# A change to a kernel

A Trainium2 kernel in raw Bass. Each change is traced through the code before it is run; then its result is given, and at the end why.

## The inputs

From the reference program:

~~~python
D_MODEL = 1024
BATCH = 1
SEQ = 1024
DEPTH = 1
CHUNK = 64
HEAD_DIM = 64
RWKV_WIDTH = D_MODEL // 2
RWKV_HEADS = RWKV_WIDTH // HEAD_DIM
ATTN_WIDTH = D_MODEL - RWKV_WIDTH
ATTN_HEADS = ATTN_WIDTH // HEAD_DIM
KV_HEADS = 2
GQA_GROUP = ATTN_HEADS // KV_HEADS
KV_WIDTH = KV_HEADS * HEAD_DIM
WINDOW = 128
WINDOW_CHUNKS = WINDOW // CHUNK
DECAY_LORA = 64
AAA_LORA = 64
GATE_LORA = 128
D_FF = -(-8 * D_MODEL // (3 * 256)) * 256
NORM_EPS = 1e-6
GN_EPS = 64e-5
L2_EPS = 1e-12
NEG_INF = -1e30
RWKV_IN_WIDTH = 3 * RWKV_WIDTH + DECAY_LORA + AAA_LORA + GATE_LORA
IN_WIDTH = RWKV_IN_WIDTH + ATTN_WIDTH + 2 * KV_WIDTH
kernel_name = "hybrid_rwkv7_swa_sink_alibi_block"
_drawn_inputs = setup_inputs
def setup_inputs(seed: int = 0) -> dict:
    key = jax.random.key(seed)
    ks = jax.random.split(key, 24)
    nrm = lambda k, shape, s: jax.random.normal(k, shape, jnp.float32) * s
    L = DEPTH
    return {
        "x": nrm(ks[0], (BATCH, SEQ, D_MODEL), 1.0),
        "norm_mix_g": 1.0 + nrm(ks[1], (L, D_MODEL), 0.02),
        "w_in": nrm(ks[2], (L, D_MODEL, IN_WIDTH), D_MODEL ** -0.5),
        "mu_shift": jax.random.uniform(ks[3], (L, RWKV_IN_WIDTH), jnp.float32),
        "w0": nrm(ks[4], (L, RWKV_WIDTH), 0.5),
        "w_up": nrm(ks[5], (L, DECAY_LORA, RWKV_WIDTH), DECAY_LORA ** -0.5),
        "a0": nrm(ks[6], (L, RWKV_WIDTH), 0.5),
        "a_up": nrm(ks[7], (L, AAA_LORA, RWKV_WIDTH), AAA_LORA ** -0.5),
        "g_up": nrm(ks[8], (L, GATE_LORA, RWKV_WIDTH), GATE_LORA ** -0.5),
        "k_k": 0.85 + nrm(ks[9], (L, RWKV_WIDTH), 0.05),
        "k_a": 1.0 + nrm(ks[10], (L, RWKV_WIDTH), 0.05),
        "r_k": nrm(ks[11], (L, RWKV_HEADS, HEAD_DIM), 0.1),
        "gn_g": 1.0 + nrm(ks[12], (L, RWKV_WIDTH), 0.02),
        "gn_b": nrm(ks[13], (L, RWKV_WIDTH), 0.02),
        "sinks": nrm(ks[14], (L, ATTN_HEADS), 1.0),
        "w_out": nrm(ks[15], (L, D_MODEL, D_MODEL), D_MODEL ** -0.5),
        "norm_ffn_g": 1.0 + nrm(ks[16], (L, D_MODEL), 0.02),
        "w_gate_up": nrm(ks[17], (L, D_MODEL, 2 * D_FF), D_MODEL ** -0.5),
        "w_down": nrm(ks[18], (L, D_FF, D_MODEL), D_FF ** -0.5),
        "norm_final_g": 1.0 + nrm(ks[19], (D_MODEL,), 0.02),
    }
def setup_inputs(seed=0):
    import zlib
    import numpy as np
    out = dict(_drawn_inputs(seed))
    spreads = {}
    factors = {'norm_mix_g': 3.053,
     'k_k': 36.311,
     'gn_g': 21.847,
     'gn_b': 21.98,
     'sinks': 25.272,
     'norm_ffn_g': 4.128,
     'norm_final_g': 8.056}
    for name, (base, spread) in spreads.items():
        noise = np.random.default_rng([zlib.crc32(name.encode()), seed]).standard_normal(out[name].shape)
        drawn = base * np.exp(spread * noise) if base else spread * noise
        out[name] = __import__('jax').numpy.asarray(drawn.astype(out[name].dtype))
    for name, factor in factors.items():
        out[name] = (out[name] * factor).astype(out[name].dtype)
    return out
~~~

## The kernel

This version passes the check below. Parts that the changes do not touch are left out, as marked.

~~~python
from contextlib import ExitStack
import numpy as np
import concourse.bass as bass
from concourse import mybir
ALU = mybir.AluOpType
ACT = mybir.ActivationFunctionType
AX_X = mybir.AxisListType.X
F32 = mybir.dt.float32
F32R = mybir.dt.float32r
U32 = mybir.dt.uint32
P = 128
T = 1024
D = 1024
NT = T // P
KD = D // P
HD = 64
H = 8
NP = H // 2
W = H * HD
NRW = 14
NAT = 6
NIN = NRW + NAT
FF = 2816
HALF = 512
GROUPS = [6, 6, 5, 5]
BAND = 192
# ... lines 27 to 29 left out
L2_EPS = 1e-12
NEG = -1e30
LEVELS = [1, 2, 4, 8, 16, 32, 64]
C_ID, C_CUM, C_UP, C_M1T, C_LEV, C_BLK, C_ONE, C_PAIR, C_END = np.cumsum([0, P, 2 * P, 2 * P, P, P * 6, P, P, 4]).tolist()
R_MU, R_A0, R_KK, R_KA, R_RK, R_GG, R_GB, R_N1, R_N2, R_END = np.cumsum(
# ... lines 35 to 61 left out
def hybrid_block(nc, x, norm_mix_g, w_in, mu_shift, w0, w_up, a0, a_up, g_up, k_k, k_a, r_k, gn_g, gn_b,
                 sinks, w_out, norm_ffn_g, w_gate_up, w_down, norm_final_g, consts, bias_in, out):
    root = ExitStack()
    def sem(name):
        return root.enter_context(nc.semaphore(name))
    BASE = (nc.sbuf_base + 31) // 32 * 32
    K = 1024
    def at(name, kb, shape, dt=F32):
        return nc.alloc_sbuf_tensor_at(name, shape, dt, offset=BASE + int(kb * K))
# ... lines 71 to 74 left out
    sg_dram = nc.dram_tensor("sg_scratch", (T, W), F32, kind="Internal").ap()
    v_dram = nc.dram_tensor("v_scratch", (T, W), F32, kind="Internal").ap()
    with root:
        bank = [root.enter_context(nc.psum_tensor(f"bank{b}", [P, HALF], F32)) for b in range(8)]
        full = [sem(f"bank_full{b}") for b in range(8)]
        free = [sem(f"bank_free{b}") for b in range(8)]
        class Jobs:
            base = [0] * 8
            def __init__(self, table, ahead=()):
                table = list(table) + list(ahead)
                self.bank_of, self.nth, self.per = dict(table), {}, [0] * 8
                for job, b in table:
                    self.nth[job] = self.per[b]
                    self.per[b] += 1
                self.start = list(Jobs.base)
                for _, b in ahead:
                    self.start[b] += 1
            def end(self, tiles):
                for b in range(8):
                    Jobs.base[b] += self.per[b] * tiles
            def before(self, job, t):
                b = self.bank_of[job]
                return t * self.per[b] + (self.start[b] + self.nth[job])
            def claim(self, pe, job, t):
                b = self.bank_of[job]
                pe.wait_ge(free[b], self.before(job, t))
                return bank[b]
            def done(self, mm, job):
                mm.then_inc(full[self.bank_of[job]], 1)
            def result(self, eng, job, t):
                b = self.bank_of[job]
                eng.wait_ge(full[b], self.before(job, t) + 1)
                return bank[b]
            def emptied(self, eng, job, t):
                eng.wait_ge(free[self.bank_of[job]], self.before(job, t) + 1)
            def read(self, ins, job):
                ins.then_inc(free[self.bank_of[job]], 1)
        class Order:
            def __init__(self, eng, name):
                self.eng, self.sem, self.n, self.turn, self.per = eng, sem(name), 0, 0, 0
            def __call__(self, ins):
                ins.then_inc(self.sem, 1)
                self.n += 1
                self.eng.wait_ge(self.sem, self.turn + self.n)
# ... lines 119 to 126 left out
        cst = at("cst", 0, [P, C_END])
        par = at("par", 7.0625, [P, R_END])
        small = at("small", 7.375, [P, 128])
        omka = small[:, 40:40 + NP]
        rn = small[:, 64:128]
        ident = cst[:, C_ID:C_ID + P]
# ... lines 133 to 135 left out
        rT, kT, vT = rkv[:, 0:4, :], rkv[:, 4:8, :], rkv[:, 8:12, :]
        hhi, hlo = at("hhi", 56, [P, KD, T], F32R), at("hlo", 88, [P, KD, T], F32R)
        wg = at("wg", 120, [P, 2, T])
        att = at("att", 128, [P, NP, T])
        vt = at("vt", 144, [P, NT + 1, P])
# ... lines 141 to 143 left out
        vpad = at("vpad", 176, [P, HD + T + HD])
        xin = at("xin", 188.5, [P, 3, D])
        kk2 = at("kk2", 188.5, [P, 2, HD + T])
        qst = at("qst", 197, [P, H, P])
        rsb = at("rsb", 201, [P, T])
        dg = at("dg", 205, [P, P])
# ... lines 150 to 167 stand in the diff
        NB = at("NB", 96, [P, H, 2, P])
        KB = at("KB", 104, [P, H, 2, P])
        X = at("X", 112, [P, H, P])
        XT = at("XT", 116, [P, H, P])
        Ts = at("Ts", 120, [P, H, P])
        alpha, rho, beta, kappa = (at(n, 124 + 2 * i, [P, NP, P]) for i, n in enumerate(("alpha", "rho", "beta", "kappa")))
        ein, einv, eex = (at(n, 132 + 2 * i, [P, NP, P]) for i, n in enumerate(("ein", "einv", "eex")))
        bt, kt_, rs_, us_ = (at(n, 138 + 2 * i, [P, W]) for i, n in enumerate(("bt", "kt", "rs", "us")))
        S, Sn = at("S", 146, [P, NP, P]), at("Sn", 148, [P, NP, P])
# ... lines 177 to 196 left out
        class Ring:
            def __init__(self, tag, kb):
# ... lines 199 to 202 left out
                self.landed = [sem(f"{tag}_landed{s}") for s in range(2)]
                self.hi_ready = sem(f"{tag}_hi")
                self.lo_ready = sem(f"{tag}_lo")
        class Layer:
# ... lines 207 to 211 left out
            def load(self, sp, s, turn, column, rows=0, first=False):
                if not first:
                    sp.wait_ge(self.ring.lo_ready, 2 * turn + (2 * self.t0 + s - 1))
                sp.dma_start(self.ring.raw[:, s, 0:self.kt, :], self.view[:, rows:rows + self.kt, bass.ds(column, P)]
                             ).then_inc(self.ring.landed[s], 16)
            def split_hi(self, act, s, turn, first=False):
                act.wait_ge(self.ring.landed[s], 16 * turn + (16 * self.t0 + 16))
                if not first:
                    act.wait_ge(full[2 * s + 1], self.J.before(f"{s}1", turn))
                act.activation(self.ring.hi[:, s, 0:self.kt, :], self.ring.raw[:, s, 0:self.kt, :], ACT.Copy
                               ).then_inc(self.ring.hi_ready, 1)
            def split_lo(self, dve, s, turn):
                dve.wait_ge(self.ring.hi_ready, 2 * turn + (2 * self.t0 + s + 1))
# ... lines 225 to 231 stand in the diff
                    c = slice(half * HALF, half * HALF + HALF)
                    n, i = 3 * self.kt, 0
                    for k in range(self.kt):
                        if ready is not None and half == 0:
                            ready(k)
                        for wpart, apart in ((self.ring.hi, ahi), (self.ring.hi, alo), (self.ring.lo, ahi)):
# ... lines 238 to 243 stand in the diff
                    c = slice(half * HALF, half * HALF + HALF)
                    for i, (wpart, apart) in enumerate(((self.ring.hi, ahi), (self.ring.hi, alo), (self.ring.lo, ahi))):
                        mm = pe.matmul(o[:, :], wpart[:, s, k, :], apart[:, k, c], start=k == 0 and i == 0,
                                       stop=k == self.kt - 1 and i == 2)
                    return mm
# ... lines 249 to 263 left out
        def row(ap):
            return ap.rearrange("p a n -> p (a n)")
        s_cst, s_cst2, s_par = sem("s_cst"), sem("s_cst2"), sem("s_par")
        s_x = [sem(f"s_x{n}") for n in range(3)]
        s_ss, s_sq, s_rs, s_c0, s_dg, s_hh, s_xr = (sem(f"s1_{n}") for n in ("ss", "sq", "rs", "c0", "dg", "hh", "xr"))
        J1 = Jobs([("par", 7)])
        J1.end(1)
        J = Jobs([("x00", 0), ("x01", 1), ("x10", 2), ("x11", 3)])
        J.end(NT // 2)
        JR = Jobs([("rs0", 4), ("rs1", 5)])
        JR.end(1)
        IN = Layer(ring1, w_in_v, KD, NIN // 2)
        nsh = NRW // 2
        def stage1_sync(sp):
            sp.dma_start(cst[:, C_ID:C_ID + P], consts[:, C_ID:C_ID + P]).then_inc(s_cst, 16)
# ... lines 279 to 286 left out
            sp.dma_start(cst[:, C_CUM:], consts[:, C_CUM:]).then_inc(s_cst2, 16)
# ... lines 288 to 293 left out
        def stage1_scalar(act):
            act.wait_ge(s_c0, 1)
            J1.emptied(act, "par", 0)
            for t in range(NT):
# ... lines 298 to 300 left out
                act.activation(praw[:, 0, 0:D], xin[:, t % 3, :], ACT.Square, accum_out=small[:, t:t + 1]).then_inc(s_ss, 1)
                for g in range(2):
                    b = J.result(act, f"x{t % 2}{g}", t // 2)
                    for k in range(4):
                        f = 4 * g + k
                        ins = act.activation(hhi[:, f, t * P:(t + 1) * P], b[:, k * P:(k + 1) * P], ACT.Copy,
                                             scale=par[:, R_N1 + f:R_N1 + f + 1])
# ... lines 308 to 312 left out
            act.activation(small[:, 8:16], small[:, 0:8], ACT.Sqrt, bias=small[:, 32:33], scale=1.0 / D).then_inc(s_sq, 1)
        def stage1_tensor(pe):
# ... lines 315 to 328 left out
            for t in range(NT):
# ... lines 330 to 332 left out
                mm = pe.matmul(b[:, (t % 4) * P:(t % 4 + 1) * P], ones, dg[:, :], start=t % 4 == 0, stop=t % 4 == 3,
                               skip_group_check=True)
# ... lines 335 to 338 left out
        def stage1_vector(dve):
            dve.memset(small[:, 32:33], EPS).then_inc(s_c0, 1)
            b = J1.result(dve, "par", 0)
            J1.read(dve.tensor_copy(par[:, :], b[:, 0:R_END]), "par")
            J1.emptied(dve, "par", 0)
            for t in range(NT):
                for g in range(2):
                    b = J.result(dve, f"x{t % 2}{g}", t // 2)
                    dve.wait_ge(s_hh, 2 * t + g + 1)
                    for k in range(4):
                        f = 4 * g + k
                        c = slice(t * P, (t + 1) * P)
                        ins = dve.scalar_tensor_tensor(hlo[:, f, c], b[:, k * P:(k + 1) * P],
# ... lines 352 to 357 left out
            order = Order(dve, "rs_order")
            dve.wait_ge(s_sq, 1)
            order(dve.reciprocal(small[:, 16:24], small[:, 8:16]))
            for t in range(NT):
                if t:
                    if t % 4:
                        dve.wait_ge(s_xr, t - t // 4)
                    else:
                        JR.result(dve, f"rs{t // 4 - 1}", 0)
                dve.tensor_scalar(dg[:, :], ident, small[:, 16 + t:17 + t], None, ALU.mult).then_inc(s_dg, 1)
            for n in range(2):
                b = JR.result(dve, f"rs{n}", 0)
# ... lines 370 to 377 stand in the diff
                for s in range(2):
# ... lines 379 to 406 stand in the diff
            dve.sem_inc(s_shift, 1)
            def normed(dst, s, half, turn):
                b = IN.J.result(dve, f"{s}{half}", turn)
                IN.J.read(dve.tensor_tensor(dst, b[:, :], rsb[:, half * HALF:(half + 1) * HALF], ALU.mult), f"{s}{half}")
            def shift(s, turn, dst, mu):
                dve.wait_ge(s_shift, 2 * turn + (s + 1))
# ... lines 413 to 417 left out
                dve.scalar_tensor_tensor(dst, pdif[:, :], mu, praw[:, s, 4:4 + T], ALU.mult, ALU.add
                                         ).then_inc(s_shift, 1)
            with dve.Fori(0, nsh - 1) as i:
                order.tile(i, 2)
                for s in range(2):
                    IN.split_lo(dve, s, i + 1)
                    shift(s, i, row(rkv[:, bass.ds(2 * i + s, 1), :]), par[:, bass.ds(2 * i + (s + R_MU), 1)])
            order.leave(nsh - 1)
            for s in range(2):
                IN.split_lo(dve, s, nsh)
                shift(s, nsh - 1, wg[:, s, :], par[:, R_MU + 12 + s:R_MU + 13 + s])
# ... lines 429 to 435 stand in the diff
                    normed(dst[:, half * HALF:(half + 1) * HALF], s, half, nsh)
# ... lines 437 to 475 stand in the diff
        A.end(NT)
        def pipelined(eng, body):
            body(-1, False, True)
            with eng.Fori(0, NT - 1) as t:
                body(t, True, True)
            body(NT - 1, True, False)
        def straight(eng, body):
            for t in range(-1, NT):
                body(t, t >= 0, t < NT - 1)
        def unit(n):
# ... lines 486 to 510 stand in the diff
            IN.J.emptied(pool, "00", IN.n - 1)
            def body(t, live, more):
                if more:
                    if live:
                        A.result(pool, f"sc{NP - 1}", t - 1)
                    for e in range(2):
                        if e:
# ... lines 518 to 523 stand in the diff
                    if t:
                        A.result(pool, "pv", t - 1)
                    pool.wait_ge(s_q, 2 * min(t + 2, NT))
                    if t and not more:
                        pool.wait_ge(s_st, t)
                    pool.tensor_copy(vst[:, :, :], vt[:, t:t + 2, :]).then_inc(s_st, 1)
# ... lines 530 to 560 stand in the diff
                    pe.wait_ge(s_q, 2 * t + 4)
                    for p in range(NP):
                        b = A.claim(pe, f"sc{p}", t)
                        for e in range(2):
                            mm = pe.matmul(b[:, e * BAND:(e + 1) * BAND], qst[:, 2 * p + e, :],
                                           kk2[:, (p // 2) ^ e, (t + 1) * P:(t + 1) * P + BAND], start=e == 0,
# ... lines 567 to 579 left out
                def values(p):
                    if not live:
                        return
                    A.emptied(pe, f"pt{p}", t)
                    for e in range(2):
                        for j in range(2):
                            mm = pe.matmul(bank[6][HD * e:HD * e + HD, p * P:(p + 1) * P],
                                           vst[:, j, (p // 2) * HD:(p // 2 + 1) * HD], pt[:, p % 2, j, e, :],
                                           start=p == 0 and j == 0, stop=p == NP - 1 and j == 1,
                                           skip_group_check=True)
                    mm.then_inc(s_pv, 1) if p < NP - 1 else A.done(mm, "pv")
# ... lines 591 to 595 left out
                    pe.wait_ge(s_st, t + 1)
                if more:
                    pe.wait_ge(s_rnx, n + 1)
                    b = A.claim(pe, "rn", t)
                    for j in range(4):
                        mm = pe.matmul(b[:, j * P:(j + 1) * P], rnx[:, n % 2, j, :, :].rearrange("p a n -> p (a n)"),
# ... lines 602 to 608 stand in the diff
                values(1)
                transposes(3)
                values(2)
                if more:
                    pe.wait_ge(s_prod, n + 1)
                    b = A.claim(pe, "bs", t)
                    A.done(pe.matmul(b[:, :], ones_blk, prod[:, n % 2, :], start=True, stop=True), "bs")
                values(3)
            straight(pe, body)
        def stage3_scalar(act):
            for n in range(8):
# ... lines 620 to 638 stand in the diff
                act.activation(rnx[:, n % 2, :, :, :], v.unsqueeze(3).to_broadcast([P, 4, 2, HD]), ACT.Copy
                               ).then_inc(s_rnx, 1)
            def key_scale(n):
                p, c = unit(n)
                if n >= 2:
                    act.wait_ge(s_prod, n - 1)
                act.activation(tm[:, n % 2, :], ab[:, p, c], ACT.Identity, bias=omka[:, p:p + 1],
                               scale=par[:, R_KA + p:R_KA + p + 1]).then_inc(s_tm, 1)
            for n in range(2):
                act.wait_ge(s_sgd[n], 16 * NT // 2)
            spread(0)
            for n in range(8):
                B.emptied(act, f"a{n}", 0)
            key_scale(0)
# ... lines 653 to 658 stand in the diff
                            act.wait_ge(s_pv, 3 * t + p - 1)
                        elif t:
                            A.result(act, "pv", t - 1)
                        act.activation(row(pt[:, p % 2, 0, :, :]), b[:, 0:2 * P], ACT.Copy)
                        ins = act.activation(row(pt[0:HD, p % 2, 1, :, :]), b[0:HD, 2 * P:4 * P], ACT.Copy)
                        A.read(ins, f"pt{p}")
# ... lines 665 to 677 left out
                    A.read(act.activation(mix[:, NP:2 * NP, t * P:(t + 1) * P], b[:, :].rearrange("p (a n) -> p a n", a=NP),
                                          ACT.Copy), "pv")
                if more:
                    p, c = unit(n)
                    act.wait_ge(s_gm, n + 1)
                    A.read(act.activation(vT[:, p, c], bank[7][:, :], ACT.Copy, scale=par[:, R_GG + p:R_GG + p + 1]), "g")
            straight(act, body)
        def stage3_vector(dve):
# ... lines 686 to 705 stand in the diff
                if live:
                    pr = sb[t % 2]
                    dve.wait_ge(s_pe, 9 * t + 9)
                    order(dve.tensor_tensor(st8[:, 5, :], st8[:, 5, :], st8[:, 4, :], ALU.add))
                    order(dve.reciprocal(st8[:, 5, :], st8[:, 5, :]))
                    dve.tensor_tensor(pr[:, :, :], pr[:, :, :], st8[:, 5, :].unsqueeze(2).to_broadcast([P, H, BAND]),
                                      ALU.mult).then_inc(s_pn, 1)
                if more:
# ... lines 714 to 716 left out
                    for p in range(NP):
                        b = A.result(dve, f"sc{p}", t)
                        ins = dve.scalar_tensor_tensor(sc[:, 2 * p:2 * p + 2, :],
# ... lines 720 to 724 left out
                        order(dve.memset(sc[:, :, 0:HD], NEG))
                    order(dve.tensor_reduce(st8[:, 0, :], sc[:, :, :], AX_X, ALU.max))
                    order(dve.tensor_tensor(st8[:, 1, :], st8[:, 0, :], snk[:, :], ALU.max))
                    dve.tensor_tensor(st8[:, 2, :], snk[:, :], st8[:, 1, :], ALU.subtract).then_inc(s_mx, 1)
                    dve.tensor_scalar(st8[:, 3, :], st8[:, 1, :], -1.0, None, ALU.mult).then_inc(s_mx, 1)
# ... lines 730 to 743 stand in the diff
                    A.emptied(dve, "bs", t)
                    b = A.result(dve, "g", t)
                    dve.scalar_tensor_tensor(mix[:, p, c], mix[:, p, c], par[:, R_GB + p:R_GB + p + 1], b[:, :],
                                             ALU.add, ALU.mult).then_inc(s_gm, 1)
            straight(dve, body)
            A.emptied(dve, "pv", NT - 1)
            A.emptied(dve, "g", NT - 2)
            dve.wait_ge(s_gm, NT)
# ... lines 752 to 760 left out
        s_z5, s_seen = sem("s_z5"), sem("s_seen")
        (s_sgt, s_vtk, s_ec, s_bk, s_ar, s_o1, s_pad, s_x1t, s_S, s_oc, s_osq, s_var, s_rstd, s_on) = (
            sem(f"s5_{n}") for n in ("sg", "v", "ec", "beta_kappa", "alpha_rho", "o1", "pad", "x1t", "S", "oc", "osq",
                                     "var", "rstd", "on"))
        up = cst[:, C_UP:C_UP + 2 * P].bitcast(U32).unsqueeze(1).to_broadcast([P, 2, 2 * P])
        def stage5_sync(sp):
            def body(t, live, more):
                if more:
# ... lines 769 to 772 left out
                    sp.dma_start(sgt[:, :], sg_dram[bass.ds((t + 1) * P, P), :]).then_inc(s_sgt, 16)
                    if live:
                        C.result(sp, "S", t)
                    else:
                        sp.wait_ge(s_vd, 16 * NT)
                    sp.dma_start(vtk[:, :], v_dram[bass.ds((t + 1) * P, P), :]).then_inc(s_vtk, 16)
            pipelined(sp, body)
        def stage5_gpsimd(pool):
# ... lines 781 to 788 left out
            def body(t, live, more):
                if live:
                    pool.wait_ge(s_var, t + 1)
                    pool.sem_inc(s_seen, 1)
                    pool.tensor_scalar(rstd, var, 1.0 / HD, GN_EPS, ALU.mult, ALU.add).then_inc(s_rstd, 1)
# ... lines 794 to 796 left out
        def stage5_tensor(pe):
            pe.wait_ge(s_z5, 6)
            def four(b, g, lhs, rhs):
                for j in range(4):
                    mm = pe.matmul(b[:, j * P:(j + 1) * P], lhs(4 * g + j), rhs(4 * g + j), start=j == 0, stop=j == 3,
                                   skip_group_check=True)
# ... lines 803 to 821 left out
            def body(t, live, more):
                if live:
                    levels(t, 1, 3)
                if more:
                    pe.wait_ge(s_sgt, 16 * t + 32)
                    for j in range(2):
                        b = C.claim(pe, f"cum{j}", t)
                        for p in (2 * j, 2 * j + 1):
                            mm = pe.matmul(b[:, (p % 2) * 2 * P:(p % 2 + 1) * 2 * P], sgt[:, p * P:(p + 1) * P],
                                           cst[:, C_CUM:C_CUM + 2 * P], start=p % 2 == 0, stop=p % 2 == 1,
                                           skip_group_check=True)
                        C.done(mm, f"cum{j}")
                if live:
# ... lines 835 to 838 left out
                    for p in range(NP):
                        pe.matmul(b[:, p * P:(p + 1) * P], alpha[:, p, :], S[:, p, :], start=p == 0, stop=False,
                                  skip_group_check=True)
# ... lines 842 to 849 left out
                    for p in range(NP):
                        mm = pe.matmul(bo[:, p * P:(p + 1) * P], rho[:, p, :], S[:, p, :], start=False, stop=False,
                                       skip_group_check=True)
# ... lines 853 to 866 left out
                    for p in range(NP):
                        c = slice(p * P, (p + 1) * P)
                        mm = pe.matmul(b[:, c], bt[:, c], us_[:, c], start=False, stop=p == NP - 1,
                                       skip_group_check=True)
# ... lines 871 to 906 left out
        def stage5_scalar(act):
            act.wait_ge(s_z5, 6)
            def body(t, live, more):
                if more:
                    if live:
                        act.wait_ge(s_S, t + 1)
                        act.activation(ec[:, 0:NP], ein[:, :, P - 1], ACT.Copy).then_inc(s_ec, 1)
# ... lines 914 to 927 left out
                if more:
                    act.wait_ge(s_ar, 2 * t + 4)
                    for i, m in enumerate((alpha, rho)):
                        for e in range(2):
                            r = slice(HD * e, HD * e + HD)
                            act.activation(apad[r, e::2, i, :], m[r, :, :], ACT.Copy).then_inc(s_pad, 1)
                if live:
                    act.wait_ge(s_oc, t + 1)
                    act.activation(osq[:, :, :], oc[:, :, :], ACT.Square).then_inc(s_osq, 1)
# ... lines 937 to 945 left out
        def stage5_vector(dve):
# ... lines 947 to 967 left out
            def body(t, live, more):
# ... lines 969 to 972 left out
                if more:
                    C.emptied(dve, "cum1", t)
                    dve.tensor_tensor(beta[:, :, :], ab[:, :, c1], einv[:, :, :], ALU.mult).then_inc(s_bk, 1)
                    dve.tensor_tensor(kappa[:, :, :], kT[:, :, c1], einv[:, :, :], ALU.mult).then_inc(s_bk, 1)
                if live:
                    levels(t, 5, 7)
                if more:
                    if live:
                        dve.wait_ge(s_o1, t + 1)
                    dve.tensor_tensor(alpha[:, :, :], kkn[:, :, c1], eex[:, :, :], ALU.mult).then_inc(s_ar, 1)
                    dve.tensor_tensor(rho[:, :, :], rT[:, :, c1], ein[:, :, :], ALU.mult).then_inc(s_ar, 1)
                if live:
# ... lines 985 to 991 left out
                    ins = dve.tensor_tensor(oc[:, :, :], o, mean.unsqueeze(2).to_broadcast([P, H, HD]), ALU.subtract)
                    C.read(ins, "O")
                    C.emptied(dve, "O", t)
                    dve.sem_inc(s_oc, 1)
                if more:
# ... lines 997 to 1001 left out
                    for p in range(NP):
                        ins = dve.scalar_tensor_tensor(S[:, p, :], Sn[:, p, :], fac[:, p:p + 1], ones_blk, ALU.mult,
                                                       ALU.mult)
                    ins.then_inc(s_S, 1)
                if live:
                    dve.wait_ge(s_osq, t + 1)
                    dve.tensor_reduce(var, osq[:, :, :], AX_X, ALU.add).then_inc(s_var, 1)
                def masked(kind, m):
                    for g in range(4):
                        b = C.result(dve, f"{kind}{g}", t)
                        dve.sem_inc(s_seen, 1)
# ... lines 1013 to 1015 left out
                if more:
# ... lines 1017 to 1020 left out
                    for g in range(2):
                        dve.tensor_tensor(XT[:, 4 * g:4 * g + 4, :], Ts[:, 4 * g:4 * g + 4, :],
                                          ident.unsqueeze(1).to_broadcast([P, 4, P]), ALU.add).then_inc(s_x1t, 1)
# ... lines 1024 to 1029 left out
                if live:
# ... lines 1031 to 1033 left out
                    ins = dve.tensor_tensor(mix[:, 0:NP, c], oc[:, :, :].rearrange("p (a b) n -> p a (b n)", a=NP),
# ... lines 1035 to 1038 left out
        s_m, s_mlo, s_xt = sem("s_mhi"), sem("s_mlo"), [sem("s_xt0"), sem("s_xt1")]
        s_x1, s_xsq, s_x1hi, s_x1lo, s_acc, s_dg2 = (sem(f"s6_{n}") for n in ("x1", "xsq", "x1hi", "x1lo", "acc", "diag"))
# ... lines 1041 to 1061 left out
        def stage6_tensor(pe):
# ... lines 1063 to 1071 left out
            for turn in range(OUT.n):
                for s in range(2):
                    OUT.products(pe, s, turn, mhi, mlo, (lambda k: pe.wait_ge(s_mlo, k + 1)) if turn + s == 0 else None)
# ... lines 1075 to 1092 left out
        def stage6_scalar(act):
            C.emptied(act, "ot", NT - 1)
            for k in range(KD):
                act.activation(mhi[:, k, :], mix[:, k, :], ACT.Copy).then_inc(s_m, 1)
# ... lines 1097 to 1157 left out
        def feed_forward(gi, G, f0):
# ... lines 1159 to 1194 left out
            def ff_vector(dve):
# ... lines 1196 to 1221 left out
                def add(s, turn):
# ... lines 1223 to 1350 left out
    given.update(consts=constants(), alibi=alibi())
# ... lines 1352 to 1358 left out
~~~

## The check

Each version is built for the chip and then run in the instruction-level simulator with its race detector on. The run must end, and the outputs must be finite and agree with the reference within bounds. A version can fail by a data race, a semaphore race, a deadlock, NaN or inf, wrong values, a read of memory that it has not written, or a refusal by the build. The simulator fills memory that was never written with NaN and refuses most reads of bytes that still belong to an earlier tile. The race detector takes semaphore waits and drains, with what follows from them, as order. Queue order serves between TensorE's matmuls and transposes, except in the row-tile case below; on another engine it does not order a compute instruction's write after an earlier compute instruction's read, whatever the distance. It also counts as data races, when nothing orders them, two engines on one PSUM bank and 32-partition quadrant, reads included; two matmuls from different row tiles of one tiling mode into one bank and quadrant; and two Pool instructions in which different Q7 cores both read or both write the same 16 partitions, the cores being counted from each operand's start partition. A wait on an engine's compute instruction covers its earlier compute instructions. Most reads of SBUF or PSUM bytes last written under another tensor's name are refused, padding included.

## Change 1, to the kernel above

~~~diff
--- before.py
+++ after.py
@@ -150,18 +150,22 @@
         prow = at("prow", 205.5, [P, P])
         kkn = at("kkn", 56, [P, NP, T])
         ab = at("ab", 72, [P, NP, T])
-        lora = at("lora", 88, [P, 4, W])
+        sq = at("sq", 180.5, [P, T])
+        sgo = at("sgo", 180.5, [P, 2, W])
+        w_upz = at("w_upz", 184.5, [P, W])
+        w0b = at("w0b", 186.5, [P, W])
+        a_upz = at("a_upz", 205.5, [P, W])
+        gup = at("gup", 94, [P, W])
         bias = at("bias", 96, [P, H, BAND])
         pt = at("pt", 108, [P, 2, 2, 2, P])
         tm = at("tm", 112, [P, 2, HALF])
-        sgo = at("sgo", 116, [P, 2, W])
         vst = at("vst", 148.5, [P, 2, P])
         vo = at("vo", 149.5, [P, W])
         st8 = at("st8", 151.5, [P, 6, H])
         snk = at("snk", 151.75, [P, H])
         mix = at("mix", 152, [P, 8, T])
         prod = at("prod", 184, [P, 2, HALF])
-        sb = [at("scores0", 102, [P, H, BAND]), at("scores1", 201, [P, H, BAND])]
+        sb = [at("scores0", 102, [P, H, BAND]), at("scores1", 88, [P, H, BAND])]
         rnx = at("rnx", 116, [P, 2, 4, 2, HD])
         gT = vT
         apad = at("apad", 88, [P, H, 2, P])
@@ -225,7 +229,7 @@
                 dve.tensor_tensor(self.ring.lo[:, s, 0:self.kt, :], self.ring.raw[:, s, 0:self.kt, :],
                                   self.ring.hi[:, s, 0:self.kt, :].bitcast(F32), ALU.subtract
                                   ).then_inc(self.ring.lo_ready, 1)
-            def products(self, pe, s, turn, ahi, alo, ready=None):
+            def products(self, pe, s, turn, ahi, alo, ready=None, after=None):
                 pe.wait_ge(self.ring.lo_ready, 2 * turn + (2 * self.t0 + s + 1))
                 for half in range(2):
                     o = self.J.claim(pe, f"{s}{half}", turn)
@@ -238,6 +242,8 @@
                             mm = pe.matmul(o[:, :], wpart[:, s, k, :], apart[:, k, c], start=i == 0, stop=i == n - 1)
                             i += 1
                     self.J.done(mm, f"{s}{half}")
+                    if after is not None:
+                        after(half)
             def products_late(self, pe, turn, ahi, alo, ready, between=None):
                 def tile(s, half, k):
                     o = bank[2 * s + half]
@@ -370,8 +376,13 @@
                 JR.read(dve.tensor_copy(rsb[:, n * HALF:(n + 1) * HALF], b[:, :]), f"rs{n}")
             JR.emptied(dve, "rs1", 0)
         s_shift, s_praw, s_att, s_z2, s_ks = sem("s_shift"), sem("s_praw"), sem("s_att"), sem("s_z2"), sem("s_ks")
-        s_wd, s_gd, s_vt0 = sem("s_wd"), sem("s_gd"), sem("s_vt0")
-        VT = Jobs([("vt0", 4), ("vt1", 5), ("vt2", 6)])
+        s_wd, s_gd, s_ssp = sem("s_wd"), sem("s_gd"), sem("s_ssp")
+        s_aup, s_wup, s_gup, s_sgo, s_vd = sem("s_aup"), sem("s_wup"), sem("s_gup"), sem("s_sgo"), sem("s_vd")
+        s_sgd = [sem("s_sgd0"), sem("s_sgd1")]
+        s_rnx, s_tm, s_gm = sem("s4_rnx"), sem("s4_tm"), sem("s4_gm")
+        s_sqr, s_nrm, s_root, s_rn, s_prod = (sem(f"s4_{n}") for n in ("sq", "nrm", "root", "rn", "prod"))
+        VT = Jobs([(f"v{n}", 4 + n % 3) for n in range(NT)] + [("ss", 7)] + [("vt0", 4), ("vt1", 5), ("vt2", 6)]
+                  + [(f"sg{n}", 4 + n % 4) for n in range(NT)])
         VT.end(1)
         def stage2_sync(sp):
             with sp.Fori(1, nsh) as i:
@@ -379,28 +390,84 @@
                     IN.load(sp, s, i, (2 * i + s) * P)
             for s in range(2):
                 IN.load(sp, s, nsh, (NRW + NP + s) * P)
-            with sp.Fori(nsh + 1, NIN // 2) as i:
-                for s in range(2):
-                    IN.load(sp, s, i, (2 * i + s - 2) * P)
+            def store_v(*tiles):
+                for n in tiles:
+                    VT.emptied(sp, f"v{n}", 0)
+                    sp.dma_start(v_dram[n * P:(n + 1) * P, :], vo[:, :]).then_inc(s_vd, 16)
+            def load_q(s, turn):
+                IN.load(sp, s, turn, (2 * turn + s - 2) * P)
+            JR.result(sp, "rs1", 0)
+            sp.dma_start(a_upz[HD:P, :], a_up[0]).then_inc(s_aup, 16)
+            sp.wait_ge(s_shift, NRW + 1)
+            sp.dma_start(w_upz[0:HD, :], w_up[0]).then_inc(s_wup, 16)
+            sp.dma_start(w0b[:, :], w0.to_broadcast([P, W])).then_inc(s_wup, 16)
+            for s in range(2):
+                load_q(s, nsh + 1)
+            store_v(0, 1, 2, 3)
+            load_q(0, nsh + 2)
+            store_v(4, 5)
+            load_q(1, nsh + 2)
+            store_v(6, 7)
             sp.wait_ge(s_att, 2)
             for e in range(2):
                 sp.dma_start(kk2[HD * e:HD * e + HD, 1, :], kk2[HD - HD * e:P - HD * e, 0, :]).then_inc(s_ks, 16)
+            for n in range(NT):
+                sp.wait_ge(s_sgo, n + 1)
+                sp.dma_start(sg_dram[n * P:(n + 1) * P, :], sgo[:, n % 2, :]).then_inc(s_sgd[n % 2], 16)
         def stage2_gpsimd(pool):
             pool.wait_ge(s_ss, NT)
             J.result(pool, "x11", NT // 2 - 1)
-            pool.memset(kk2[:, 0, 0:HD], 0.0)
+            pool.memset(kk2[:, 0, 0:HD], 0.0).then_inc(s_z2, 1)
+            pool.wait_ge(s_z2, 1)
             pool.memset(qst[:, :, :], 0.0).then_inc(s_z2, 1)
+            pool.wait_ge(s_z2, 2)
+            JR.result(pool, "rs1", 0)
+            pool.memset(a_upz[0:HD, :], 0.0).then_inc(s_z2, 1)
+            pool.wait_ge(s_z2, 3)
+            pool.wait_ge(s_shift, NRW + 1)
+            pool.memset(w_upz[HD:P, :], 0.0).then_inc(s_z2, 1)
+            pool.wait_ge(s_z2, 4)
         def stage2_scalar(act):
-            with act.Fori(1, NIN // 2) as i:
+            with act.Fori(1, nsh + 1) as i:
                 for s in range(2):
                     IN.split_hi(act, s, i)
+            def squares(p):
+                if p:
+                    act.wait_ge(s_ssp, p)
+                act.activation(sq[:, :], kT[:, p, :], ACT.Square, scale=par[:, R_KK + p:R_KK + p + 1]).then_inc(s_sqr, 1)
+            def keep_v(*tiles):
+                for n in tiles:
+                    b = VT.result(act, f"v{n}", 0)
+                    if n:
+                        act.wait_ge(s_vd, 16 * n)
+                    VT.read(act.activation(vo[:, :], b[:, :], ACT.Copy), f"v{n}")
+            def decay(*tiles):
+                for n in tiles:
+                    VT.emptied(act, f"sg{n}", 0)
+                    act.activation(sgo[:, n % 2, :], sgo[:, n % 2, :], ACT.Sigmoid).then_inc(s_sgo, 1)
             act.wait_ge(s_shift, NRW + 1)
             act.activation(wg[0:HD, 0, :], wg[0:HD, 0, :], ACT.Tanh).then_inc(s_wd, 1)
             act.activation(wg[:, 1, :], wg[:, 1, :], ACT.Sigmoid).then_inc(s_gd, 1)
+            squares(0)
+            keep_v(0, 1)
+            squares(1)
+            IN.split_hi(act, 0, nsh + 1)
+            keep_v(2, 3)
+            squares(2)
+            keep_v(4, 5)
+            squares(3)
+            IN.split_hi(act, 1, nsh + 1)
+            keep_v(6, 7)
             for n in range(3):
                 b = VT.result(act, f"vt{n}", 0)
                 m = min(4, NT + 1 - 4 * n)
                 VT.read(act.activation(vt[:, 4 * n:4 * n + m, :], b[:, 0:m * P], ACT.Copy), f"vt{n}")
+            IN.split_hi(act, 0, nsh + 2)
+            decay(0, 1, 2, 3)
+            IN.split_hi(act, 1, nsh + 2)
+            decay(4, 5, 6, 7)
+            act.wait_ge(s_nrm, 1)
+            act.activation(rn, rn, ACT.Sqrt).then_inc(s_root, 1)
         def stage2_vector(dve):
             order = Order(dve, "shift_order")
             order(dve.memset(praw[:, :, 0:4], 0.0))
@@ -429,7 +496,7 @@
             dve.wait_ge(s_shift, NRW + 1)
             order(dve.memset(vpad[:, 0:HD], 0.0))
             order(dve.memset(vpad[:, HD + T:], 0.0))
-            dve.wait_ge(s_z2, 1)
+            dve.wait_ge(s_z2, 2)
             for s, dst in ((0, kk2[:, 0, HD:]), (1, vpad[:, HD:HD + T])):
                 IN.split_lo(dve, s, nsh + 1)
                 for half in range(2):
@@ -437,39 +504,84 @@
                 IN.J.emptied(dve, f"{s}0", nsh)
                 IN.J.emptied(dve, f"{s}1", nsh)
                 dve.sem_inc(s_att, 2)
-            with dve.Fori(nsh + 1, NIN // 2 - 1) as i:
-                for s in range(2):
-                    IN.split_lo(dve, s, i + 1)
-                    for half in range(2):
-                        normed(row(att[:, bass.ds(2 * i + (s - 2 * nsh - 2), 1), half * HALF:(half + 1) * HALF]), s, half, i)
-            for s in range(2):
+            b = VT.result(dve, "ss", 0)
+            VT.read(dve.tensor_scalar(rn, b[:, 0:8 * NT], L2_EPS * L2_EPS, None, ALU.max), "ss")
+            VT.emptied(dve, "ss", 0)
+            dve.sem_inc(s_nrm, 1)
+            def queries(s, turn):
                 for half in range(2):
-                    normed(att[:, 2 + s, half * HALF:(half + 1) * HALF], s, half, NIN // 2 - 1)
+                    normed(att[:, 2 * (turn - nsh - 1) + s, half * HALF:(half + 1) * HALF], s, half, turn)
+            def decay(*tiles):
+                for n in tiles:
+                    b = VT.result(dve, f"sg{n}", 0)
+                    if n >= 2:
+                        dve.wait_ge(s_sgd[n % 2], 16 * (n // 2))
+                    VT.read(dve.tensor_tensor(sgo[:, n % 2, :], b[:, :], w0b[:, :], ALU.add), f"sg{n}")
+            dve.wait_ge(s_wup, 32)
+            IN.split_lo(dve, 0, nsh + 2)
+            queries(0, nsh + 1)
+            decay(0, 1)
+            queries(1, nsh + 1)
+            decay(2, 3)
+            IN.split_lo(dve, 1, nsh + 2)
+            decay(4, 5, 6, 7)
+            queries(0, nsh + 2)
+            dve.wait_ge(s_root, 1)
+            dve.reciprocal(rn, rn).then_inc(s_rn, 1)
+            queries(1, nsh + 2)
         def stage2_tensor(pe):
             for s in range(2):
                 for g in range(2):
                     J.emptied(pe, f"x{s}{g}", NT // 2 - 1)
-            with pe.Fori(0, NIN // 2 - 1) as i:
+            with pe.Fori(0, nsh) as i:
                 for s in range(2):
                     IN.products(pe, s, i, hhi, hlo)
-            pe.wait_ge(s_att, 4)
-            for n in range(3):
-                b = VT.claim(pe, f"vt{n}", 0)
-                m = min(4, NT + 1 - 4 * n)
-                for j in range(m):
-                    mm = pe.transpose(b[:, j * P:(j + 1) * P], vpad[:, (4 * n + j) * P:(4 * n + j + 1) * P], ident)
-                VT.done(mm, f"vt{n}")
-            for s in range(2):
-                IN.products(pe, s, NIN // 2 - 1, hhi, hlo)
-            pe.wait_ge(s_shift, NRW + 1)
-        s_lz, s_lora, s_sgo, s_vd = sem("s_lz"), sem("s_lora"), sem("s_sgo"), sem("s_vd")
-        s_sgd = [sem("s_sgd0"), sem("s_sgd1")]
-        s_rnx, s_tm, s_gm = sem("s4_rnx"), sem("s4_tm"), sem("s4_gm")
-        s_kkr, s_sqr, s_nrm, s_root, s_rn, s_prod = (sem(f"s4_{n}") for n in ("kkr", "sq", "nrm", "root", "rn", "prod"))
+            def values(*tiles):
+                for n in tiles:
+                    b = VT.claim(pe, f"v{n}", 0)
+                    for p in range(NP):
+                        mm = pe.transpose(b[:, p * P:(p + 1) * P], vT[:, p, n * P:(n + 1) * P], ident)
+                    VT.done(mm, f"v{n}")
+            def sums(p):
+                if p == 0:
+                    VT.claim(pe, "ss", 0)
+                pe.wait_ge(s_sqr, p + 1)
+                for t in range(NT):
+                    mm = pe.matmul(bank[7][:, 8 * t + 2 * p:8 * t + 2 * p + 2], sq[:, t * P:(t + 1) * P],
+                                   cst[:, C_PAIR:C_PAIR + 2], start=t == 0 and p == 0, stop=t == NT - 1 and p == NP - 1,
+                                   skip_group_check=True)
+                mm.then_inc(s_ssp, 1) if p < NP - 1 else VT.done(mm, "ss")
+            def attention_values():
+                pe.wait_ge(s_att, 4)
+                for n in range(3):
+                    b = VT.claim(pe, f"vt{n}", 0)
+                    m = min(4, NT + 1 - 4 * n)
+                    for j in range(m):
+                        mm = pe.transpose(b[:, j * P:(j + 1) * P], vpad[:, (4 * n + j) * P:(4 * n + j + 1) * P], ident)
+                    VT.done(mm, f"vt{n}")
+            def decay(*tiles):
+                for n in tiles:
+                    b = VT.claim(pe, f"sg{n}", 0)
+                    VT.done(pe.matmul(b[:, :], wg[:, 0, n * P:(n + 1) * P], w_upz[:, :], start=True, stop=True), f"sg{n}")
+            def last_turns(turn, s, half):
+                n = 4 * (turn - nsh) + 2 * s + half
+                if 1 <= n <= 4:
+                    sums(n - 1)
+                    values(2 * n - 2, 2 * n - 1)
+                elif n == 5:
+                    attention_values()
+                elif 6 <= n <= 9:
+                    if n == 6:
+                        pe.wait_ge(s_wd, 1)
+                        pe.wait_ge(s_wup, 32)
+                        pe.wait_ge(s_z2, 4)
+                    decay(2 * n - 12, 2 * n - 11)
+            for turn in range(nsh, NIN // 2):
+                for s in range(2):
+                    IN.products(pe, s, turn, hhi, hlo, after=lambda half: last_turns(turn, s, half))
         s_bias, s_snk, s_zp = sem("s_bias"), sem("s_snk"), sem("s_zp")
         s_q, s_st, s_sc, s_mx, s_pe, s_pn, s_pv = (sem(f"s3_{n}") for n in ("q", "v", "sc", "mx", "exp", "norm", "pv"))
-        B = Jobs([(f"a{n}", n) for n in range(8)] + [(f"v{n}", n) for n in range(8)] + [("ss", 0)]
-                 + [(f"sg{n}", n) for n in range(8)])
+        B = Jobs([(f"a{n}", (4 + n) % 8) for n in range(8)])
         B.end(1)
         A = Jobs([(f"pt{p}", 4 + p % 2) for p in range(NP)] + [("pv", 6)],
                  [(f"sc{p}", p) for p in range(NP)] + [("rn", 0), ("g", 7), ("bs", 1)])
@@ -486,25 +598,10 @@
             return n // 2, slice((n % 2) * HALF, (n % 2 + 1) * HALF)
         def stage3_sync(sp):
             IN.J.result(sp, "11", IN.n - 1)
-            sp.wait_ge(s_lz, 1)
-            sp.dma_start(lora[HD:P, 1, :], a_up[0]).then_inc(s_lora, 16)
-            sp.dma_start(lora[0:HD, 0, :], w_up[0]).then_inc(s_lora, 16)
-            sp.dma_start(lora[:, 3, :], w0.to_broadcast([P, W])).then_inc(s_lora, 16)
-            sp.dma_start(lora[:, 2, :], g_up[0]).then_inc(s_lora, 16)
+            sp.dma_start(gup[:, :], g_up[0]).then_inc(s_gup, 16)
             sp.dma_start(bias[:, :, :], bias_in.rearrange("p (h n) -> p h n", h=H)).then_inc(s_bias, 16)
             sp.dma_start(snk[:, :], sinks.to_broadcast([P, H])).then_inc(s_snk, 16)
-            for n in range(NT):
-                B.emptied(sp, f"v{n}", 0)
-                sp.dma_start(v_dram[n * P:(n + 1) * P, :], vo[:, :]).then_inc(s_vd, 16)
-            for n in range(NT):
-                sp.wait_ge(s_sgo, n + 1)
-                sp.dma_start(sg_dram[n * P:(n + 1) * P, :], sgo[:, n % 2, :]).then_inc(s_sgd[n % 2], 16)
         def stage3_gpsimd(pool):
-            IN.J.result(pool, "11", IN.n - 1)
-            pool.memset(lora[:, 0:2, :], 0.0).then_inc(s_lz, 1)
-            pool.wait_ge(s_lz, 1)
-            pool.memset(pt[:, :, :, :, :], 0.0).then_inc(s_zp, 1)
-            pool.wait_ge(s_zp, 1)
             IN.J.emptied(pool, "11", IN.n - 1)
             IN.J.emptied(pool, "01", IN.n - 1)
             IN.J.emptied(pool, "10", IN.n - 1)
@@ -518,6 +615,9 @@
                             pool.wait_ge(s_q, 2 * t + 3)
                         elif t > 0:
                             pool.wait_ge(s_st, t)
+                        elif t == 0:
+                            pool.memset(pt[:, :, :, :, :], 0.0).then_inc(s_zp, 1)
+                            pool.wait_ge(s_zp, 1)
                         r = slice(HD * e, HD * e + HD)
                         pool.tensor_copy(qst[r, e::2, :], att[r, :, (t + 1) * P:(t + 2) * P]).then_inc(s_q, 1)
                 if live:
@@ -530,31 +630,13 @@
             VT.emptied(pool, "vt2", 0)
             straight(pool, body)
         def stage3_tensor(pe):
-            pe.wait_ge(s_lora, 4 * 16)
-            pe.wait_ge(s_wd, 1)
+            pe.wait_ge(s_aup, 16)
             for n in range(8):
                 b = B.claim(pe, f"a{n}", 0)
-                B.done(pe.matmul(b[:, :], lora[:, 1, (n // 2) * P:(n // 2 + 1) * P],
+                B.done(pe.matmul(b[:, :], a_upz[:, (n // 2) * P:(n // 2 + 1) * P],
                                  wg[:, 0, (n % 2) * HALF:(n % 2 + 1) * HALF], start=True, stop=True), f"a{n}")
-            for n in range(8):
-                b = B.claim(pe, f"v{n}", 0)
-                for p in range(NP):
-                    mm = pe.transpose(b[:, p * P:(p + 1) * P], vT[:, p, n * P:(n + 1) * P], ident)
-                B.done(mm, f"v{n}")
-            b = B.claim(pe, "ss", 0)
-            pe.wait_ge(s_sqr, NP)
-            for t in range(NT):
-                for p in range(NP):
-                    mm = pe.matmul(b[:, 8 * t + 2 * p:8 * t + 2 * p + 2], mix[:, p, t * P:(t + 1) * P],
-                                   cst[:, C_PAIR:C_PAIR + 2], start=t == 0 and p == 0, stop=t == NT - 1 and p == NP - 1,
-                                   skip_group_check=True)
-            B.done(mm, "ss")
-            for n in range(8):
-                b = B.claim(pe, f"sg{n}", 0)
-                B.done(pe.matmul(b[:, :], wg[:, 0, n * P:(n + 1) * P], lora[:, 0, :], start=True, stop=True), f"sg{n}")
             pe.wait_ge(s_ks, 32)
-            pe.wait_ge(s_zp, 1)
-            pe.wait_ge(s_gd, 1)
+            pe.wait_ge(s_gup, 16)
             def body(t, live, more):
                 n = t + 1
                 if more:
@@ -602,7 +684,7 @@
                                        ident, start=j == 0, stop=j == 3, skip_group_check=True)
                     A.done(mm, "rn")
                     b = A.claim(pe, "g", t)
-                    A.done(pe.matmul(b[:, :], lora[:, 2, (n // 2) * P:(n // 2 + 1) * P], wg[:, 1, unit(n)[1]],
+                    A.done(pe.matmul(b[:, :], gup[:, (n // 2) * P:(n // 2 + 1) * P], wg[:, 1, unit(n)[1]],
                                      start=True, stop=True), "g")
                 values(0)
                 transposes(2)
@@ -620,19 +702,6 @@
                 p, c = unit(n)
                 b = B.result(act, f"a{n}", 0)
                 B.read(act.activation(ab[:, p, c], b[:, :], ACT.Sigmoid, bias=par[:, R_A0 + p:R_A0 + p + 1]), f"a{n}")
-            for p in range(NP):
-                act.wait_ge(s_kkr, p + 1)
-                act.activation(mix[:, p, :], kkn[:, p, :], ACT.Square).then_inc(s_sqr, 1)
-            for n in range(8):
-                b = B.result(act, f"v{n}", 0)
-                if n:
-                    act.wait_ge(s_vd, 16 * n)
-                B.read(act.activation(vo[:, :], b[:, :], ACT.Copy), f"v{n}")
-            for n in range(8):
-                B.emptied(act, f"sg{n}", 0)
-                act.activation(sgo[:, n % 2, :], sgo[:, n % 2, :], ACT.Sigmoid).then_inc(s_sgo, 1)
-            act.wait_ge(s_nrm, 1)
-            act.activation(rn, rn, ACT.Sqrt).then_inc(s_root, 1)
             act.wait_ge(s_rn, 1)
             def spread(n):
                 v = rn.rearrange("p (t h) -> p t h", h=H)[:, 4 * (n % 2):4 * (n % 2) + 4, 2 * (n // 2):2 * (n // 2) + 2]
@@ -653,6 +722,8 @@
             def body(t, live, more):
                 n = t + 1
                 if live:
+                    if t == 0:
+                        act.wait_ge(s_zp, 1)
                     for p in range(NP):
                         b = A.result(act, f"pt{p}", t)
                         if p >= 2:
@@ -686,20 +757,8 @@
             order = Order(dve, "prep_order")
             order(dve.tensor_scalar(omka, par[:, R_KA:R_KA + NP], -1.0, 1.0, ALU.mult, ALU.add))
             IN.J.result(dve, "11", IN.n - 1)
-            for p in range(NP):
-                dve.tensor_scalar(kkn[:, p, :], kT[:, p, :], par[:, R_KK + p:R_KK + p + 1], None, ALU.mult
-                                  ).then_inc(s_kkr, 1)
-            b = B.result(dve, "ss", 0)
-            B.read(dve.tensor_scalar(rn, b[:, 0:8 * NT], L2_EPS * L2_EPS, None, ALU.max), "ss")
-            B.emptied(dve, "ss", 0)
-            dve.sem_inc(s_nrm, 1)
-            for n in range(8):
-                b = B.result(dve, f"sg{n}", 0)
-                if n >= 2:
-                    dve.wait_ge(s_sgd[n % 2], 16 * (n // 2))
-                B.read(dve.tensor_tensor(sgo[:, n % 2, :], b[:, :], lora[:, 3, :], ALU.add), f"sg{n}")
-            dve.wait_ge(s_root, 1)
-            dve.reciprocal(rn, rn).then_inc(s_rn, 1)
+            for n in range(2):
+                dve.wait_ge(s_sgd[n], 16 * NT // 2)
             dve.wait_ge(s_bias, 16)
             dve.wait_ge(s_snk, 16)
             def body(t, live, more):
@@ -730,14 +789,15 @@
                     n = t + 1
                     p, c = unit(n)
                     b = A.result(dve, "rn", t)
-                    A.read(dve.tensor_tensor(kkn[:, p, c], kkn[:, p, c], b[:, :], ALU.mult), "rn")
+                    A.read(dve.scalar_tensor_tensor(kkn[:, p, c], kT[:, p, c], par[:, R_KK + p:R_KK + p + 1], b[:, :],
+                                                    ALU.mult, ALU.mult), "rn")
+                    A.emptied(dve, "rn", t)
                     dve.wait_ge(s_tm, n + 1)
                     order(dve.tensor_tensor(kT[:, p, c], kT[:, p, c], tm[:, n % 2, :], ALU.mult))
                     if n >= 2:
                         A.result(dve, "bs", t - 2)
                     dve.scalar_tensor_tensor(prod[:, n % 2, :], rT[:, p, c], par[:, R_RK + p:R_RK + p + 1], kT[:, p, c],
                                              ALU.mult, ALU.mult).then_inc(s_prod, 1)
-                    A.emptied(dve, "rn", t)
                     order(dve.scalar_tensor_tensor(ab[:, p, c], kkn[:, p, c], -1.0, ab[:, p, c], ALU.mult, ALU.mult))
                     b = A.result(dve, "bs", t)
                     A.read(dve.tensor_tensor(mix[:, p, c], b[:, :], vT[:, p, c], ALU.mult), "bs")
~~~

### Trace

1. Hunks in order.
 - Allocations: `lora` goes. New are `sq` (180.5 to 184.5), `w_upz` (184.5), `w0b` (186.5), `a_upz` (205.5 to 207.5) and `gup` (94); `sgo` moves from 116 to 180.5. `scores1` moves from 201 to 88.
 - `products` gains `after`.
 - `VT` holds v, ss, vt and sg jobs on banks 4 to 7.
 - stage2_sync: explicit loads, `vo` stores and `sgo` stores. stage2_gpsimd: two more memsets.
 - stage2_scalar and stage2_vector: squares, `keep_v`, decay and `rn` interleaved with turns 8 and 9. stage2_tensor: `last_turns`.
 - `B` keeps only a-jobs on `(4 + n) % 8`. Stage 3 loses the moved blocks. The `pt` memset moves into pool body t=0.
 - `kkn` is computed from `kT`, and `A.emptied(dve, "rn", t)` moves up.

2. Space. The printed top rises from 207 KiB (old scores1, 201+6) to 207.5 KiB, or 212,480 bytes above `BASE`. The Trainium skill's SBUF page gives about 208 KiB usable, so only a few hundred bytes remain if `BASE` is not counted within that. `BASE` is not printed as a number; nothing printed shows an overflow.

3. Do the new tiles land on live bytes? `a_upz` overlaps `prow` (205.5 to 206), a stage 1 tile. SP and Pool both wait for `JR.result(..., "rs1", 0)`, a PE instruction after the parameter work, and the DMA rows 64:128 and memset rows 0:64 are disjoint. `sq`, `w_upz` and `w0b` sit between `vpad` (ends 180.5) and 188.5, where `praw` and `pdif` presumably lie; their lines are left out. ACT, SP and Pool all wait for `s_shift >= 15`: 14 shifts plus `sem_inc(s_shift, 1)`, reached only at the last shift. `vo` at 149.5 starts above `vt` (144+4.5); the ring's address is left out.

4. Bank order. Bank 4: v0, v3, v6, vt0, sg0, sg4. Bank 5: v1, v4, v7, vt1, sg1, sg5. Bank 6: v2, v5, vt2, sg2, sg6. Bank 7: ss, sg3, sg7. In `last_turns`, n runs 0 to 11: n=1..4 gives `sums(0..3)` with v0 to v7, n=5 gives vt, n=6..9 gives sg0 to sg7. Issue order matches `nth` on every bank.

5. Deadlock, first trip (turn 7). PE at n=1 needs `s_sqr >= 1`. ACT gives it after its loop i=1..7 and `s_shift` 15, which need only turn 6 products and turn 7 splits. `keep_v(1)` needs `s_vd` 16. SP stores v0 after `load_q(1, 8)`, which waits for `lo_ready >= 16`, met by DVE's turn 7 split. At n=2, `squares(1)` needs `s_ssp` 1, already given. At n=3, ACT first does `split_hi(0, 8)` (needs the turn 7 "01" result, done) and `keep_v(2, 3)`.

6. Middle trip. PE turn 8 slot 0 needs `lo_ready` 17, from DVE after `hi_ready` 17. `keep_v(5)` needs `s_vd` 80; store 4 follows `load_q(0, 9)`, which needs `lo_ready` 17: met. `squares(3)` needs `s_ssp` 3, from n=3. `split_hi(1, 8)` then lets DVE write `vpad` and raise `s_att` to 4, which PE awaits at n=5. `keep_v(7)` needs `s_vd` 112; store 6 follows `load_q(1, 9)`, needing `lo_ready` 18, given by that same DVE split. No cycle.

7. Last trip. ACT `split_hi(0, 9)` precedes its `decay(0..3)`, so DVE `split_lo(0, 9)` gets `hi_ready` 19. DVE takes `queries(0, 8)`, `decay(0, 1)`, `queries(1, 8)`, `decay(2, 3)`; PE supplies sg0..3 at n=6 and 7. ACT then reaches `split_hi(1, 9)`, giving 20. PE supplies sg4..7 at n=8 and 9 before needing `lo_ready` 20. `s_root` follows ACT's last sigmoid. It ends.

8. Is the open group in bank 7 sound? Only t=0, p=0 has start, so it clears the bank's bits once. Each (t, p) writes its own two columns; with bits clear the matmul overwrites, by the skill's PSUM page. No other matmul touches bank 7 before DVE reads ss. `(R_KK * kT)^2` equals the old square of `kkn`, and `rn` has 64 columns for 8*NT=64.

9. Reuse. `sq`: ACT waits for `s_ssp` before overwriting; DVE writes `sgo` over it only after ss. `vo` n waits for `s_vd >= 16n`, so one store is in flight. `sgo` n waits for `s_sgd[n % 2] >= 16 * (n // 2)`: n=2 gives 16, n=7 gives 48. The sum `s_wup` is waited for only at its full 32.

10. `prod` (184 to 188) covers the end of `sgo`, `w_upz` and part of `w0b`. Could DVE overtake its own `w0b` reads? It waits for both `s_sgd` at 64; those stores follow ACT's sigmoids, which wait for every sg read. ACT makes the same wait before writing `mix` tile 7 at 180. Ordered.

11. Dropped waits. `s_gd` goes, but PE waits for `s_sqr` from later ACT instructions, which covers the sigmoid. `s_wd` is awaited at n=6. `s_z2 >= 4` at n=6 covers the zeros of `w_upz` and `a_upz`; `s_wup` and `s_aup` cover the rest. `values` reads `vT` with no direct wait, yet `sums` comes first and waits for `s_sqr`, which follows `s_shift` 15.

12. `pt` memset at pool t=0. The earlier Pool copy on partitions 64:128 uses other cores for those partitions; `A.result(pool, "sc3", -1)` comes from PE after its `s_q >= 2` wait, so it is ordered. ACT waits for `s_zp` before its first `pt` copy, and PE reads `pt` only after ACT.

13. `kkn` from `kT`: DVE reads `kT[:, p, c]`, then overwrites it in place. Queue order does not order that pair. `A.emptied(dve, "rn", t)` now stands between them and waits for the reader's own increment, which also serves the later read of `kkn`.

14. `scores1` at 88 and `gup` at 94 lie on `hlo`. DVE and SP wait for PE's last "11" result, which covers the `hlo` reads. `bias` starts at 96 and `scores0` stays at 102. `apad` (88 to 96) now lies on the last tile's scores (t=7 is odd), whereas it lay on `lora` before. The waits ahead of its clearing are in left-out stage5_gpsimd lines. DVE ends stage 3 behind `A.emptied(dve, "pv", NT - 1)`, but Pool's own wait is unseen.

15. `B` runs a0..a3 on banks 4 to 7 and a4..a7 on 0 to 3, whose last queries are awaited by claim. `ab` over `hhi` is written after a0's result, hence after all products. Every printed suspicion closes. The riskiest visible access is the in-place `kT` write, closed by the moved `A.emptied(dve, "rn", t)`. The remaining doubt is the unseen `apad` clear and the margin of a few hundred bytes. The forecast is a pass.

Verdict before the run: it passes the check (chance of passing: 77 in 100).

### Result

The version failed with a data race.

~~~text
RaceCondition: Single-core race (core 0)
READ(small_51) without proper synchronization with prior op WRITE(small_51) which is DVE instruction #179, but this READ is only synchronized with DVE instructions through #178.
Prior Instruction I-6184 : DVE TensorScalarPtr out=[dt.float32@small_51_set+40:[[128, 128], [1, 4]]] in=[dt.float32@par_50_set+22:[[54, 128], [1, 4]], -1, 1] op0=AluOpType.mult reverse0=False op1=AluOpType.add reverse1=False apply_transpose=False is_tensor_scalar_addr=False is_scalar_tensor_tensor=False is_tensor_tensor_scan=False negate_second_output=False  update:S[prep_order]++1
Current Instruction I-5050 : ACT Activation wait:S[bank_free3]>=15 out=[dt.float32@tm_77_set:[[1024, 128], [1, 512]]] in=[dt.float32@ab_68_set:[[4096, 128], [1, 512]], dt.float32@small_51_set+40:[[128, 128], [1, 1]], dt.float32@par_50_set+22:[[54, 128], [1, 1]], 0] func=ActivationFunctionType.Identity  update:S[s4_tm]++1
~~~

## Trying a fix

The write is DVE's `omka` computation, `small` column 40, with `S[prep_order]++1`, DVE #179. The read is ACT's activation in `key_scale`, whose `bias` is `omka` and which raises `s4_tm`. ACT is ordered only through DVE #178. Before the change, `s_kkr`, `s_nrm` and the final `s_rn` all followed that first `order(...)` of `stage3_vector`. The change moved the `s_rn` reciprocal into `stage2_vector`, ahead of `omka`, and dropped `s_kkr`. Before `key_scale(0)`, ACT now waits for its own `a` reads, the `s_sgd` stores and `s_rn`; none of them follows `omka`. A repair has to order `omka` before an increment that ACT awaits. Computing it before the moved reciprocal restores that through `s_rn`, covers every `key_scale`, and needs no new semaphore. No other printed ACT read has lost its producer this way.

~~~diff
--- before.py
+++ after.py
@@ -527,4 +527,5 @@
             decay(4, 5, 6, 7)
             queries(0, nsh + 2)
+            order(dve.tensor_scalar(omka, par[:, R_KA:R_KA + NP], -1.0, 1.0, ALU.mult, ALU.add))
             dve.wait_ge(s_root, 1)
             dve.reciprocal(rn, rn).then_inc(s_rn, 1)
@@ -756,5 +757,4 @@
         def stage3_vector(dve):
             order = Order(dve, "prep_order")
-            order(dve.tensor_scalar(omka, par[:, R_KA:R_KA + NP], -1.0, 1.0, ALU.mult, ALU.add))
             IN.J.result(dve, "11", IN.n - 1)
             for n in range(2):
~~~

ACT waits for `s_rn` before `key_scale(0)`, and that increment now follows `omka` on DVE, so the reported read is ordered. `par` is long since written, no space is added, and both `Order` objects count their own calls, so neither count breaks. The added wait is only for DVE's own instruction and cannot close a cycle. What remains is a later fault that this one hid, most likely around the left-out `apad` clearing. Chance of passing: 77 in 100.

The patched version passed the check.

The run confirms that the reported read is now ordered and that no second fault was hidden; the patched version was not run on a chip. It cures the fault by giving `s_rn` back what it covered before, and gives up no part of the change. The wait inside `order` is more than is needed, since the reciprocal's increment already covers `omka`. The forecast's worry about the left-out `apad` lines was a guess, and no fault showed there.

## Why change 1 failed

The deciding rule is the check's own: a wait on an engine's compute instruction covers its earlier compute instructions, and nothing later on that queue. In the passing kernel, ACT's wait for `s_rn` protected `omka` because the reciprocal came after it in `stage3_vector`. `prep_order` makes only DVE wait for itself.

The Trainium skill's overview page says engines synchronize only through semaphores, so a chip has nothing that forces this order. Yet DVE issues `omka` right after its last bank 3 read, while ACT must still await the a7 matmul and its sigmoid. Whether a chip would read stale values is unclear; not run.

The trace in hindsight. Step 11, "Dropped waits", is where the fault belonged. It treated `s_gd`, `s_wd`, `s_z2` and `s_aup`, but not `s_rn`, whose increment moved across a stage boundary while its wait stayed in `stage3_scalar`. No step visited `omka` at all.

The diff showed the reciprocal leaving `stage3_vector` below an unchanged line that writes `omka`, and `key_scale` reads it as its bias. Listing the DVE instructions issued before `s_rn` in both versions would have exposed the loss. So would the a7 claim, whose count on bank 3 is 4 + 10 = 14: it is met by DVE's last query read there, one instruction before `omka`.

Step 15's "Every printed suspicion closes" was true only of the suspicions raised. It was wrong to call the in-place `kT` write the riskiest visible access: the write of `omka` and its read in `key_scale` are both printed, and no wait ordered them. The doubts it kept, the `apad` clear and the margin of a few hundred bytes, are in the patched version too, which passed.

To carry over. When an increment moves earlier on its engine's queue, list the reads and writes that it used to follow and no longer does, and find every waiter that relied on it for them, including for small constants such as a bias operand.
